# A change to a kernel

A Trainium2 kernel in raw Bass. Each change is traced through the code before it is run; then its result is given, and at the end why.

## The inputs

From the reference program:

~~~python
D_MODEL = 2048
BATCH = 1
SEQ = 256
DEPTH = 1
CHUNK = 64
D_MIX = D_MODEL
D_A = D_MIX // 2
D_B = D_MIX - D_A
GROUP_DIM = 64
N_GROUPS_A = D_A // GROUP_DIM
N_GROUPS_B = D_B // GROUP_DIM
CONV_A_WIDTH = 3
CONV_B_WIDTH = 31
D_IN = 3 * D_A + 2 * D_B
D_FF = 4 * D_MODEL
EPS = 1e-6
HEAD_DIM = 128
H_A = 4
H_B = 6
H_C = 6
N_HEADS = H_A + H_B + H_C
H_SOFT = H_B + H_C
MIX_WIDTH = N_HEADS * HEAD_DIM
N_BRANCH = 3
D_FF_2 = -(-(8 * D_MODEL) // (3 * 256)) * 256
Q_BLOCK = 128
MOBA_BLOCK = 256
MOBA_TOPK = 3
MOBA_Q_CHUNK = 32
DILATIONS = ((128, 1), (512, 4), (2048, 16))
BAND_BLOCK = 128
N_BUCKETS = 32
MAX_DISTANCE = 2048
RMS_EPS = 1e-6
NEG_INF = -1e30
_drawn_inputs = setup_inputs
def setup_inputs(seed=0):
    out = dict(first_inputs(seed))
    for name, value in second_inputs(seed + 1).items():
        if name != "x":
            out[name + "_2"] = value
    return out
def setup_inputs(seed=0):
    import zlib
    import numpy as np
    out = dict(_drawn_inputs(seed))
    spreads = {}
    factors = {'ln_b_gain': 5.358,
     'ln_b_bias': 6.458,
     'mix_post_gain': 3.519,
     'mlp_pre_gain': 4.043,
     'mlp_post_gain': 4.452,
     'g_mix_2': 8.0,
     'q_gain_2': 8.0,
     'k_gain_2': 8.0,
     'g_ffn_2': 6.31}
    for name, (base, spread) in spreads.items():
        noise = np.random.default_rng([zlib.crc32(name.encode()), seed]).standard_normal(out[name].shape)
        drawn = base * np.exp(spread * noise) if base else spread * noise
        out[name] = __import__('jax').numpy.asarray(drawn.astype(out[name].dtype))
    for name, factor in factors.items():
        out[name] = (out[name] * factor).astype(out[name].dtype)
    return out
~~~

## The kernel

This version passes the check below. Parts that the changes do not touch are left out, as marked.

~~~python
from contextlib import ExitStack
import concourse.bass as bass
import numpy as np
from concourse import mybir
F32 = mybir.dt.float32
F32R = mybir.dt.float32r
U16 = mybir.dt.uint16
ACT = mybir.ActivationFunctionType
ALU = mybir.AluOpType
AX = mybir.AxisListType
P = 128
D = 2048
S = 256
TT = S // P
W = 512
NCH = D // W
RING = 4
KS = 2
KT = D // P
SPU = KT // KS
EPS = 1e-6
D_A = D // 2
K_A, K_B = 3, 31
# ... lines 24 to 28 left out
SUM_RING, ADD_RING = 4, 3
FF1 = 4 * D
FF2 = 5632
NH = 16
# ... lines 33 to 36 left out
G_MIXPRE, G_MLPPRE, G_MIX2, G_FFN2 = 0, 16, 32, 48
G_CBIAS, G_LNG, G_LNB, G_CONVA = 64, 72, 80, 88
# ... lines 39 to 41 left out
U_IN, U_OUT, U_MLP, U_QK, U_V, U_G0, U_B0, U_J, U_OUT2, U_FF = 0, 10, 14, 46, 54, 58, 61, 64, 82, 86
G_IN, G_OUT, G_MLP, G_QK, G_V, G_G0, G_B0, G_J, G_OUT2, G_FF = 0, 80, 112, 368, 432, 464, 488, 496, 592, 624
# ... lines 44 to 53 stand in the diff
def build_program(nc, t):
    ctx = ExitStack()
    with ctx:
        base = -(-nc.sbuf_base // 32) * 32
        ctx.enter_context(nc.sbuf_tensor("arena", [P, 207 * 256], F32))
        def at(name, kb, shape, dt=F32):
            return nc.alloc_sbuf_tensor_at(name, shape, dt, offset=base + int(kb * 1024))
# ... lines 61 to 67 left out
        a_hi = at("a_hi", 48, [P, KT, S], F32R)
        a_lo = at("a_lo", 64, [P, KT, S], F32R)
        b_hi = at("b_hi", 80, [P, KT, S], F32R)
        b_lo = at("b_lo", 96, [P, KT, S], F32R)
# ... lines 72 to 86 left out
        dg = at("dg", 170, [P, TT, P])
        yb = at("yb", 153.5, [P, CT, S])
        tap_sum = [at("tap_sum0", 88, [P, 4, S]), at("tap_sum1", 92, [P, 4, S]),
# ... lines 90 to 98 stand in the diff
        gain = at("gain", 176, [P, D])
        gate = at("gate", 176, [P, 3, TT, W])
        ev = at("ev", 188, [P, 2, TT, W])
        zz = at("zz", 196, [P, TT, W])
# ... lines 103 to 113 left out
        cols = at("cols", 201.5, [P, 3 * P])
# ... lines 115 to 120 left out
        qkg = at("qkg", 206.125, [P, 2 * NH])
# ... lines 122 to 131 left out
        tp = ps("tp", [P, 2, W])
# ... lines 133 to 139 left out
        evacuated = sem("evacuated")
        turned = sem("turned")
        split_hi = sem("split_hi")
        split_lo = sem("split_lo")
        took = sem("took")
        z_ready = sem("z_ready")
        planes_ready = sem("planes_ready")
        planes_turned = sem("planes_turned")
        join_done = sem("join_done")
# ... lines 149 to 166 left out
        h_ready = sem("h_ready")
# ... lines 168 to 188 left out
        wide_zero = sem("wide_zero")
# ... lines 190 to 194 left out
        w_in2 = t["w_in_2"][0].rearrange("(k p) n -> p k n", p=P)
        w_br = t["w_branch_2"][0].rearrange("(k p) n -> p k n", p=P)
        w_out2 = t["w_out_2"][0].rearrange("(k p) n -> p k n", p=P)
# ... lines 198 to 235 left out
        def _(sp):
            def load(s, g, src):
                ring = s % RING
                if g is not None:
                    sp.wait_ge(lo_ready, g - RING + 1)
# ... lines 241 to 252 stand in the diff
                sp.dma_start(h[:, :, c], x_v[:, :, c]).then_inc(x_in[c], 16)
                load(c, None, w_in[:, ks(c), IN_COLS[0]:IN_COLS[0] + W])
# ... lines 255 to 257 left out
            for r0, name, n in small:
                src = t[name][0]
                src = (src.rearrange("(c p) -> c p", p=P) if len(src.shape) == 1
                       else src.rearrange("k (c p) -> (k c) p", p=P))
                sp.dma_start(rows[r0:r0 + n, 0, :], src).then_inc(rows_in, 16)
            taps = t["conv_b_w"][0].rearrange("k (c p) -> (k c) p", p=P)
            for i in range(2):
                sp.dma_start(rows[0:124, 1 + i, :], taps[124 * i:124 * (i + 1), :]).then_inc(rows_in, 16)
            sp.dma_start(rows[0:H_SOFT, 3, :], t["q_gain_2"][0]).then_inc(rows_in, 16)
            sp.dma_start(rows[H_SOFT:2 * H_SOFT, 3, :], t["k_gain_2"][0]).then_inc(rows_in, 16)
            sp.dma_start(onehot[:, :], t["onehot"]).then_inc(line_in, 16)
            sp.dma_start(lmask[:, :], t["lmask"]).then_inc(line_in, 16)
            sp.dma_start(relb[:, :], t["rel_bias_2"]).then_inc(line_in, 16)
# ... lines 271 to 275 left out
            with sp.Fori(0, NCH // 2) as j:
                src = w_out[:, :, bass.ds(sp.snap(j * (2 * W)), 2 * W)]
                for i in range(2 * SPU):
                    part, unit, s = i // SPU, i // RING % 2, i % RING
                    load(i, G_OUT + j * (2 * SPU) + i,
                         src[:, ks(part * RING + s), unit * W:(unit + 1) * W])
            for b in range(FF1 // D):
# ... lines 283 to 323 stand in the diff
                            src = w_gu[:, ks(s), c0:c0 + W]
                        else:
                            c0 = (v - 2 * NCH) * W
                            src = w_dn2[:, b * KT + KS * s:b * KT + KS * s + KS, c0:c0 + W]
# ... lines 328 to 334 stand in the diff
                    load(g, g, w_gu[:, ks(s), c0:c0 + W])
            for j in range(NCH):
                for s in range(6):
                    g = G_DN3 + 6 * j + s
                    load(g, g, w_dn2[:, 2 * KT + KS * s:2 * KT + KS * s + KS, j * W:(j + 1) * W])
            for j in range(NCH):
                sp.wait_ge(h_ready, 3 * NCH + j + 1)
                sp.dma_start(out_v[:, :, j], h[:, :, j]).then_inc(out_stored, 16)
            sp.wait_ge(out_stored, 16 * NCH)
        @block.tensor
        def _(pe):
            def slots(g0, u, s_from, s_to, hi, lo, split0=None, n=SPU, k0=0, ring0=0, pair=0):
                if s_from == 0 and not (isinstance(u, int) and u < 2):
                    pe.wait_ge(evacuated, u - 1)
                for s in range(s_from, s_to):
                    if split0 is not None:
                        pe.wait_ge(split_lo, split0 + s + 1)
                    pe.wait_ge(lo_ready, g0 + (s + 1))
                    ring = (ring0 + s) % RING
                    for k in range(KS):
                        kt = k0 + KS * s + k
                        for tk in range(TT):
                            out = acc[:, pair, tk, :]
                            xh, xl = (part[:, kt, tk * P:(tk + 1) * P] for part in (hi, lo))
                            wh, wl = w_hi[:, ring, k, :], w_lo[:, ring, k, :]
                            nc.tensor.matmul(out, xh, wl, start=s == 0 and k == 0, stop=False)
                            nc.tensor.matmul(out, xh, wh, start=False, stop=False)
                            mm = nc.tensor.matmul(out, xl, wh, start=False,
                                                  stop=s == n - 1 and k == KS - 1)
                    mm.then_inc(slot_used, 1)
            def turn(src, need, free=None, banks=turn_banks[0]):
                pe.wait_ge(*need)
                for g in range(2):
                    if free is not None:
                        pe.wait_ge(free[0], free[1] + g)
                    for k in range(2):
                        for tk in range(TT):
                            c = (2 * g + k) * P
                            tr = nc.tensor.transpose(
                                banks[g][:, (2 * k + tk) * P:(2 * k + tk + 1) * P],
                                src[:, tk, c:c + P], ident[:, :])
                    tr.then_inc(turned, 1)
            def turn_residual(g, u, need, split0):
                for c in range(NCH):
                    free = (split_lo, split0 + 2 * c - 3) if c > 1 else None
# ... lines 380 to 440 left out
            def mlp_block(b, chunks_too):
# ... lines 442 to 450 left out
                for j in range(NCH):
                    gj = g + (NCH + j) * SPU
                    split0 = sp_ if j == 0 else None
                    slots(gj, u + (NCH + j), 0, SPU, b_hi, b_lo, split0=split0, pair=j % 2)
            mlp_block(0, True)
            for b in range(1, FF1 // D):
                mlp_block(b, False)
            turn_residual(G_QK, U_QK, [(h_ready, NCH + c + 1) for c in range(NCH)], S_N2)
            pe.wait_ge(split_lo, S_N2 + SPU)
            for i in range(NCH):
                for p_ in range(2):
# ... lines 462 to 468 stand in the diff
                return qkT[:, NH + n, :]
            def attend(n):
                if n < NH:
                    if n == 0:
                        pe.wait_ge(took, K_QK + 16)
# ... lines 474 to 520 left out
            def branches(g, u, ring0, pair0):
                s0 = 0
                for b, n in enumerate(BR_SLOTS):
                    slots(g + s0, u + b, 0, n, b_hi, b_lo, n=n, k0=KS * s0, ring0=ring0 + s0,
                          pair=(pair0 + b) % 2)
                    s0 += n
            pe.wait_ge(split_lo, S_O + NH)
            branches(G_B0, U_B0, 0, U_B0 % 2)
# ... lines 529 to 556 stand in the diff
                    kw = dict(split0=split0, n=down_slots, pair=j % 2, ring0=j * down_slots)
                    slots(gd + j * down_slots, ud + j, 0, 2, b_hi, b_lo, **kw)
                    if j == 0 and b == 2:
                        turn(zz, (z_ready, z + pairs))
                    slots(gd + j * down_slots, ud + j, 2, down_slots, b_hi, b_lo, **kw)
# ... lines 562 to 565 left out
        def _(act):
            def ticks(g0, s_from, s_to, ring0=0):
                for s in range(s_from, s_to):
                    ring = (ring0 + s) % RING
                    if isinstance(g0, int):
                        act.wait_ge(landed[ring], 16 * ((g0 + s) // RING + 1))
                        if g0 + s >= RING:
                            act.wait_ge(slot_used, g0 + s - RING + 1)
                    else:
                        act.wait_ge(landed[ring], g0 * 4 + 16 * (s // RING + 1))
                        act.wait_ge(slot_used, g0 + (s - RING + 1))
                    nc.scalar.activation(w_hi[:, ring], raw[:, ring], ACT.Copy).then_inc(hi_ready, 1)
            def evacuate(pair, used, dst, n=None, func=ACT.Copy):
# ... lines 579 to 582 left out
                for tk in range(TT):
                    a_ = nc.scalar.activation(dst[:, tk], acc[:, pair, tk], func,
                                              scale=rs[:, n, tk:tk + 1])
                a_.then_inc(evacuated, 1)
            def split(turned0, dst, k0, gain0=None, banks=turn_banks[0]):
                for g in range(2):
                    act.wait_ge(turned, turned0 + (g + 1))
                    if gain0 is None:
                        nc.scalar.activation(dst[:, bass.ds(k0 + 2 * g, 2), :].rearrange(
                            "p k s -> p (k s)"), banks[g], ACT.Copy).then_inc(split_hi, 1)
                        continue
                    for k in range(2):
                        kt = k0 + 2 * g + k
                        a_ = nc.scalar.activation(dst[:, kt, :], banks[g][:, k * S:(k + 1) * S],
# ... lines 597 to 616 stand in the diff
                        act.wait_ge(squared, before + (tk - 1))
                    nc.scalar.activation(junk[:, tk], src[:, tk], ACT.Square,
                                         accum_out=ssq[:, n, tk, c:c + 1]).then_inc(squared, 1)
# ... lines 620 to 629 left out
            def scale_taps():
                for i, (half_, k) in enumerate(SCALED):
                    act.wait_ge(took, 2 * half_ + 2)
                    p_ = i // 2
                    if i % 2 == 0:
                        dst = tap_sum[p_ % SUM_RING]
                        if p_ >= SUM_RING:
                            act.wait_ge(pair_added, p_ - SUM_RING + 1)
                    else:
                        dst = tap_add[p_ % ADD_RING]
# ... lines 640 to 642 left out
                    for q in range(4):
                        c = 4 * half_ + q
                        a_ = nc.scalar.activation(dst[:, q, :], gT[:, c, k:k + S],
# ... lines 646 to 657 left out
            def take_product(i):
                dst, pad, c0 = (gT, K_B - 1, 4 * i) if i < 2 else (cvT, K_A - 1, 4 * (i - 2))
# ... lines 660 to 666 left out
            for u in range(10):
# ... lines 668 to 692 left out
                if u >= 8:
                    for g in range(2):
                        act.wait_ge(ya, 2 * (u - 8) + g + 1)
                        k0 = 4 * (u - 8) + 2 * g
# ... lines 697 to 699 left out
            for c in range(CT):
                if c % 4 == 0:
                    act.wait_ge(ln_dve, 6 + c // 4)
                nc.scalar.activation(yb[:, c, :], convb[:, c, :], ACT.Silu,
                                     scale=cols[:, G_LNG + c:G_LNG + c + 1],
# ... lines 705 to 711 left out
            for j in range(NCH):
# ... lines 713 to 722 left out
                act.wait_ge(evacuated, U_OUT + j + 1)
                squares(1, j, ev[:, j % 2], 8 + 2 * j)
            def residual(n, g, turned0, gain0, before):
# ... lines 726 to 730 left out
                for c in range(NCH):
                    squares(n, c, h[:, :, c], before + 2 * c)
            residual(2, G_MLP, T_N1, G_MLPPRE, 16)
            def mlp_block(b, last=False):
                g = G_MLP + b * (2 * NCH * SPU)
# ... lines 736 to 743 stand in the diff
                    first = isinstance(b, int) and b + j == 0
                    unit_ticks(j, RING if first else 0, SPU)
                    act.wait_ge(rs_ok, 3)
                    act.wait_ge(z_ready, b * NCH + (4 + j))
                    act.wait_ge(ev_read, b * NCH + 4)
                    evacuate(j % 2, g + (j + 1) * SPU, ev[:, j % 2], 2)
                for j in range(NCH):
                    unit_ticks(NCH + j, 0, SPU - (last and j == NCH - 1))
                    act.wait_ge(z_ready, b * NCH + 8)
# ... lines 753 to 761 left out
            with act.Fori(0, NCH) as i:
                for p_ in range(2):
                    g = G_QK + i * (2 * SPU) + p_ * SPU
                    ticks(g, SPU, SPU + RING)
                    act.wait_ge(rs_ok, 5)
# ... lines 767 to 779 stand in the diff
                    act.wait_ge(att_dve, att_dve_at["sum", n - 1])
                    nc.scalar.activation(x0[:, :], x0[:, :], ACT.Exp).then_inc(att_act, 1)
                elif H_STICK < n <= NH:
                    act.wait_ge(turned, T_ATT + n)
                    act.wait_ge(valued, n - 1)
                    nc.scalar.activation(pT[:, :], tp[:, (n - 1) % 2, 0:3 * P], ACT.Copy
                                         ).then_inc(took, 1)
                if n >= 2:
                    act.wait_ge(valued, n - 1)
                    nc.scalar.activation(b_hi[:, n - 2, :], po[:, 0:S], ACT.Copy).then_inc(split_hi, 1)
# ... lines 790 to 818 left out
            def merge(g, mstep0, z0, pair0):
                s0 = 0
                for b, n in enumerate(BR_SLOTS):
                    ticks(g, RING + s0, RING + s0 + n)
                    s0 += n
                    act.wait_ge(z_ready, z0)
                    if b == 2:
                        act.wait_ge(mstep, mstep0 + 1)
                    p_ = (pair0 + b) % 2
                    evacuate(p_, g + s0, ev[:, p_])
            for b in range(3):
                act.wait_ge(evacuated, U_B0)
                nc.scalar.activation(gate[:, b], gate[:, b], ACT.Sigmoid).then_inc(gated, 1)
            merge(G_B0, 0, 28, U_B0 % 2)
# ... lines 833 to 863 stand in the diff
                    act.wait_ge(rs_ok, 6)
                    if j % 2 == 0:
                        act.wait_ge(z_ready, z + j // 2)
# ... lines 867 to 872 left out
                for j in range(NCH):
# ... lines 874 to 881 left out
                    act.wait_ge(z_ready, z + pairs)
                    if j > 1:
                        if last:
                            act.wait_ge(h_ready, 3 * NCH + j - 1)
# ... lines 886 to 892 stand in the diff
        def _(dve):
            def tick(g0, s, ring0=0):
                ring = (ring0 + s) % RING
                dve.wait_ge(hi_ready, g0 + (s + 1))
                nc.vector.tensor_tensor(w_lo[:, ring], raw[:, ring], w_hi[:, ring].bitcast(F32),
                                        ALU.subtract).then_inc(lo_ready, 1)
            def ticks(g0, s_from, s_to):
                for s in range(s_from, s_to):
                    tick(g0, s)
            def split(split0, hi, lo, k0, gain0=None, banks=turn_banks[0]):
                for g in range(2):
                    dve.wait_ge(split_hi, split0 + (g + 1))
                    if gain0 is None:
                        hi_, lo_ = (x[:, bass.ds(k0 + 2 * g, 2), :].rearrange("p k s -> p (k s)")
                                    for x in (hi, lo))
                        nc.vector.tensor_tensor(lo_, banks[g], hi_.bitcast(F32), ALU.subtract
                                                ).then_inc(split_lo, 1)
                        continue
                    for k in range(2):
                        kt = k0 + 2 * g + k
                        v = nc.vector.scalar_tensor_tensor(
                            lo[:, kt, :], banks[g][:, k * S:(k + 1) * S],
# ... lines 915 to 932 stand in the diff
                dve.wait_ge(ssum, 2 * n + 1)
                nc.vector.tensor_scalar(ms[:, n, :], ms[:, n, :], 1.0 / D, EPS, ALU.mult, ALU.add
                                        ).then_inc(ssum, 1)
            nc.vector.memset(qkg[:, :], 1.0).then_inc(step0, 1)
            dve.wait_ge(cols_T, 1)
            nc.vector.tensor_copy(cols[:, 0:KT], sc[:, 0:KT]).then_inc(cols_ok, 1)
# ... lines 939 to 1127 left out
            mean_square(2, 24)
            def mlp_block(b, last=False):
                g, u = G_MLP + b * (2 * NCH * SPU), U_MLP + b * (2 * NCH)
# ... lines 1131 to 1137 stand in the diff
                    first = isinstance(b, int) and b + j == 0
                    unit_ticks(j, RING if first else 0, SPU)
                    dve.wait_ge(evacuated, u + (j + 1))
                    if first:
                        dve.wait_ge(turned, T_N1)
                    else:
# ... lines 1144 to 1150 stand in the diff
                    unit_ticks(NCH + j, 0, SPU - (last and j == NCH - 1))
                    if last and j:
                        dve.wait_ge(squared, b * (2 * NCH) + (24 + 2 * j))
                        gained(j - 1)
                    dve.wait_ge(evacuated, u + (NCH + j + 1))
# ... lines 1156 to 1163 left out
            mean_square(3, 56)
            residual(3, G_QK, S_N2, G_MIX2, True)
            mean_square(4, 64)
            with dve.Fori(0, NCH) as i:
                for p_ in range(2):
# ... lines 1169 to 1175 stand in the diff
                                            ).then_inc(qstep, 1)
                    dve.wait_ge(qstep, v0 + 1)
                    nc.vector.reduce_sum(qss[:, :], heads, AX.X).then_inc(qstep, 1)
                    dve.wait_ge(qstep, v0 + 2)
                    nc.vector.tensor_scalar(qms[:, :], qss[:, :], 1.0 / P, EPS, ALU.mult, ALU.add
                                            ).then_inc(qstep, 1)
                    tick(g, SPU + RING)
                    dve.wait_ge(qpool, i * 2 + (p_ + 1))
# ... lines 1184 to 1189 stand in the diff
                    v.then_inc(att_dve, 1)
                def behind(stage, m):
                    dve.wait_ge(att_dve, att_dve_at[stage, m])
# ... lines 1193 to 1195 left out
                if 1 <= n <= H_STICK:
                    dve.wait_ge(turned, T_ATT + n)
                    step(nc.vector.tensor_tensor(x0[:, :], x1[:, :], tp[:, (n - 1) % 2, 0:3 * P],
                                                 ALU.add))
                if n >= 2:
                    dve.wait_ge(split_hi, S_O + n - 1)
# ... lines 1202 to 1225 left out
                elif n < NH:
# ... lines 1227 to 1249 left out
                    dve.wait_ge(turned, T_ATT + n)
                    for i, (a_, b_) in enumerate(parts):
                        step(nc.vector.tensor_scalar(x2[:, a_:b_], x1[:, a_:b_], rden[:, i:i + 1],
                                                     None, ALU.mult))
            for u in range(U_V, U_B0):
                for s in range(RING if u == U_V else 0, SPU):
# ... lines 1256 to 1262 stand in the diff
                    s0 += n
# ... lines 1264 to 1269 stand in the diff
                    nc.vector.tensor_tensor(e_, gate[:, b], e_, ALU.mult).then_inc(mstep, 1)
# ... lines 1271 to 1305 stand in the diff
                    if j % 2 == 0:
                        continue
                    dve.wait_ge(evacuated, u + (j + 1))
                    dve.wait_ge(planes_ready, 2 * X_FF + b * (2 * NCH) + (j - 1))
                    nc.vector.tensor_tensor(zz[:, :, :], ev[:, 0], ev[:, 1], ALU.mult
                                            ).then_inc(z_ready, 1)
# ... lines 1312 to 1319 stand in the diff
                        ticks(g, RING + s0, RING + s0 + 3)
                        lo_of(pairs - 1)
# ... lines 1322 to 1325 left out
                    dve.wait_ge(evacuated, u + (2 * pairs + j + 1))
                    if last:
                        dve.wait_ge(folded, j + 1)
                        nc.vector.tensor_tensor(h[:, :, j], h[:, :, j], ev[:, j % 2], ALU.add
                                                ).then_inc(h_ready, 1)
# ... lines 1331 to 1338 stand in the diff
        def _(pool):
            nc.gpsimd.memset(mean_w[:, :], 1.0 / D_A)
# ... lines 1341 to 1347 left out
            def root(n):
                pool.wait_ge(ssum, 2 * n + 2)
                nc.gpsimd.tensor_tensor(rs[:, n, :], ms[:, n, :], half[:, :], ALU.pow
                                        ).then_inc(rs_ok, 1)
# ... lines 1352 to 1368 left out
            for m in range(H_SOFT):
                pool.wait_ge(evacuated, U_MLP + m + 2)
# ... lines 1371 to 1374 left out
            root(4)
            with pool.Fori(0, NCH) as i:
                for p_ in range(2):
                    pool.wait_ge(qstep, i * 6 + (NCH + 3 * p_ + 3))
                    nc.gpsimd.tensor_tensor(
# ... lines 1380 to 1386 stand in the diff
            pool.wait_ge(line_out, 16 * (H_SOFT + 1))
            for m in range(H_SOFT):
                if m >= 2:
# ... lines 1390 to 1398 stand in the diff
    far = np.minimum(16 + np.floor(np.log(d / 16) / np.log(2048 / 16) * 16).astype(np.int64), 31)
    bucket = np.where(dist < 16, np.maximum(dist, 0), far)
# ... lines 1401 to 1431 left out
~~~

## The check

Each version is built for the chip and then run in the instruction-level simulator with its race detector on. The run must end, and the outputs must be finite and agree with the reference within bounds. A version can fail by a data race, a semaphore race, a deadlock, NaN or inf, wrong values, a read of memory that it has not written, or a refusal by the build. The simulator fills memory that was never written with NaN and refuses most reads of bytes that still belong to an earlier tile.

## Change 1, to the kernel above

~~~diff
--- before.py
+++ after.py
@@ -44,10 +44,10 @@
 G_FF3 = G_FF + 192
 G_DN3 = G_FF3 + 48
 G_END = G_DN3 + 24
-T_X, T_IN, T_N1, T_N2, T_QK, T_ATT, T_M, T_N3, T_FF = 0, 8, 20, 28, 36, 52, 68, 76, 84
+T_X, T_IN, T_N1, T_N2, T_ATT, T_FF = 0, 8, 20, 28, 36, 52
 S_X, S_YA, S_YB, S_N1, S_MLP, S_N2, S_O, S_M, S_N3, S_FF = 0, 8, 12, 16, 24, 56, 64, 80, 88, 96
 K_QK, K_ATT = 8, 24
-X_MLP, X_FF = 0, 16
+X_MLP, X_QK, X_M, X_N3, X_FF = 0, 16, 24, 28, 32
 IN_COLS = [3 * D_A, 4 * D_A, 3 * D_A + W, 4 * D_A + W, D_A, 2 * D_A, D_A + W, 2 * D_A + W, 0, W]
 ATT_SLOTS = (7, 11, 15, 18, 22, 25, 27, 30, 32, 35, 37, 39, 42, 44, 47, 49, 52, 54)
 BR_SLOTS = (H_STICK // KS, H_BLOCK // KS, H_DIL // KS)
@@ -90,9 +90,11 @@
                    at("tap_sum2", 104, [P, 4, S]), at("tap_sum3", 108, [P, 4, S])]
         tap_add = [at("tap_add0", 124, [P, 4, S]), at("tap_add1", 171, [P, 4, S]),
                    at("tap_add2", 184, [P, 4, S])]
-        planes = at("planes", 144, [P, TT, 2, W], U16)
-        planesT = at("planesT", 148, [P, 2, 4, S], U16)
-        joined = at("joined", 152, [P, 4, S])
+        planes, planesT, joined = {}, {}, {}
+        for stage, kb in (("ff", 144), ("qk", 176), ("mix", 112)):
+            planes[stage] = at(f"planes_{stage}", kb, [P, TT, 2, W], U16)
+            planesT[stage] = at(f"planesT_{stage}", kb + 4, [P, 2, 4, S], U16)
+            joined[stage] = at(f"joined_{stage}", kb + 8, [P, 4, S])
         qkT = at("qkT", 144, [P, 2 * NH, S])
         m_hi = at("m_hi", 144, [P, KT, S], F32R)
         m_lo = at("m_lo", 160, [P, KT, S], F32R)
@@ -241,12 +243,12 @@
                 sp.dma_start(raw[:, ring, 0:src.shape[1]], src).then_inc(landed[ring], 16)
             def ks(s):
                 return slice(KS * s, KS * s + KS)
-            def turn_planes(n):
+            def turn_planes(n, stage):
                 for tk in range(TT):
                     sp.wait_ge(planes_ready, 2 * n + tk + 1)
                     sp.dma_start(
-                        planesT.rearrange("p t k s -> p (t k) s")[:, :, tk * P:(tk + 1) * P],
-                        planes[:, tk].rearrange("p t c -> p (t c)"), transpose=True
+                        planesT[stage].rearrange("p t k s -> p (t k) s")[:, :, tk * P:(tk + 1) * P],
+                        planes[stage][:, tk].rearrange("p t c -> p (t c)"), transpose=True
                     ).then_inc(planes_turned, 16)
             sp.dma_start(ident[:, :], t["ident"]).then_inc(ident_in, 16)
             for c in range(NCH):
@@ -283,41 +285,47 @@
                 g = G_MLP + b * (2 * NCH * SPU)
                 for v in range(2 * NCH):
                     if 0 <= v - 2 < NCH:
-                        turn_planes(X_MLP + b * NCH + v - 2)
+                        turn_planes(X_MLP + b * NCH + v - 2, "ff")
                     for s in range(SPU):
                         c0 = v % NCH * W
                         src = (w_up[:, ks(s), b * D + c0:b * D + c0 + W] if v < NCH
                                else w_down[:, b * KT + KS * s:b * KT + KS * s + KS, c0:c0 + W])
                         load(s, g + v * SPU + s, src)
-            with sp.Fori(0, 3 * NCH) as j:
-                src = w_in2[:, :, bass.ds(sp.snap(j * W), W)]
+            for v in range(3 * NCH):
                 for s in range(SPU):
-                    load(s, G_QK + j * SPU + s, src[:, ks(s)])
+                    if s == 2 and 2 <= v < 2 * NCH + 2:
+                        turn_planes(X_QK + v - 2, "qk")
+                    load(s, G_QK + v * SPU + s, w_in2[:, ks(s), v * W:(v + 1) * W])
             for b in range(3):
                 for s in range(SPU):
                     g = G_G0 + b * SPU + s
                     load(g, g, w_in2[:, ks(s), (3 + b) * D:(3 + b) * D + W])
             for s in range(SPU):
                 load(s, G_B0 + s, w_br[:, ks(s), 0:W])
-            with sp.Fori(1, NCH) as j:
+            for j in range(1, NCH):
                 g = G_J - 4 * SPU + j * (4 * SPU)
-                col = sp.snap((j - 1) * W)
                 for b in range(3):
-                    src = w_in2[:, :, (3 + b) * D + W:(4 + b) * D][:, :, bass.ds(col, W)]
                     for s in range(SPU):
-                        load(s, g + (b * SPU + s), src[:, ks(s)])
-                src = w_br[:, :, W:][:, :, bass.ds(col, W)]
+                        if (b, s) == (1, 1):
+                            turn_planes(X_M + j - 1, "mix")
+                        c0 = (3 + b) * D + j * W
+                        load(s, g + (b * SPU + s), w_in2[:, ks(s), c0:c0 + W])
                 for s in range(SPU):
-                    load(s, g + (3 * SPU + s), src[:, ks(s)])
-            with sp.Fori(0, NCH) as j:
-                src = w_out2[:, :, bass.ds(sp.snap(j * W), W)]
+                    load(s, g + (3 * SPU + s), w_br[:, ks(s), j * W:(j + 1) * W])
+            for j in range(NCH):
                 for s in range(SPU):
-                    load(s, G_OUT2 + j * SPU + s, src[:, ks(s)])
+                    if (j, s) == (1, 1):
+                        turn_planes(X_M + 3, "mix")
+                    if j > 1 and s == 0:
+                        turn_planes(X_N3 + j - 2, "mix")
+                    load(s, G_OUT2 + j * SPU + s, w_out2[:, ks(s), j * W:(j + 1) * W])
             for b in range(2):
                 g = G_FF + b * (3 * NCH * SPU)
                 for v in range(3 * NCH):
+                    if b == 0 and v < 2:
+                        turn_planes(X_N3 + 2 + v, "mix")
                     if v % 2 and 3 <= v < 2 * NCH + 3:
-                        turn_planes(X_FF + b * NCH + (v - 3) // 2)
+                        turn_planes(X_FF + b * NCH + (v - 3) // 2, "ff")
                     for s in range(SPU):
                         if v < 2 * NCH:
                             c0 = v % 2 * FF2 + b * D + v // 2 * W
@@ -328,7 +336,7 @@
                         load(s, g + v * SPU + s, src)
             for j in range(6):
                 if j in (3, 5):
-                    turn_planes(X_FF + 2 * NCH + (j - 3) // 2)
+                    turn_planes(X_FF + 2 * NCH + (j - 3) // 2, "ff")
                 for s in range(SPU):
                     g = G_FF3 + j * SPU + s
                     c0 = 2 * D + (j // 2) * W + (j % 2) * FF2
@@ -462,7 +470,6 @@
                     g, u = G_QK + i * (2 * SPU) + p_ * SPU, U_QK + i * 2 + p_
                     slots(g, u, SPU - 2, SPU, a_hi, a_lo, pair=p_)
                     slots(g + SPU, u + 1, 0, SPU - 2, a_hi, a_lo, pair=p_ ^ 1)
-                    turn(zz, (z_ready, i * 2 + (21 + p_)), (took, i * 4 + (K_QK + 2 * p_ - 1)))
             def q_of(n):
                 return qkT[:, n, :]
             def k_of(n):
@@ -529,28 +536,17 @@
             for j in range(1, NCH):
                 g, u = G_J - 4 * SPU + j * (4 * SPU), U_J - 6 + j * 6
                 for b in range(3):
-                    slots(g + b * SPU, u + b, 0, 2, a_hi, a_lo, pair=b % 2)
-                    if b == 0:
-                        turn(zz, (z_ready, j + 28), (split_lo, S_M - 3 + j * 2))
-                    slots(g + b * SPU, u + b, 2, SPU, a_hi, a_lo, pair=b % 2)
+                    slots(g + b * SPU, u + b, 0, SPU, a_hi, a_lo, pair=b % 2)
                 branches(g + 3 * SPU, u + 3, 0, 1)
             for j in range(NCH):
                 split0 = S_M if j == 0 else None
-                slots(G_OUT2 + j * SPU, U_OUT2 + j, 0, 2, m_hi, m_lo, split0=split0, pair=j % 2)
-                if j == 0:
-                    turn(zz, (z_ready, 32), (split_lo, S_M + 5))
-                else:
-                    turn(h[:, :, j - 1, :], (h_ready, 2 * NCH + j), (split_lo, S_N3 + 2 * j - 3))
-                slots(G_OUT2 + j * SPU, U_OUT2 + j, 2, SPU, m_hi, m_lo, split0=split0, pair=j % 2)
+                slots(G_OUT2 + j * SPU, U_OUT2 + j, 0, SPU, m_hi, m_lo, split0=split0, pair=j % 2)
             def ff_block(b, pairs, down_slots):
                 g, u = G_FF + b * (3 * NCH * SPU), U_FF + b * (3 * NCH)
                 z, sp_ = 32 + b * NCH, S_FF + b * (2 * NCH)
                 for j in range(2 * pairs):
                     split0 = S_N3 if b == 0 and j == 0 else None
-                    slots(g + j * SPU, u + j, 0, 2, a_hi, a_lo, split0=split0, pair=j % 2)
-                    if split0 is not None:
-                        turn(h[:, :, 3, :], (h_ready, 3 * NCH), (split_lo, S_N3 + 5))
-                    slots(g + j * SPU, u + j, 2, SPU, a_hi, a_lo, split0=split0, pair=j % 2)
+                    slots(g + j * SPU, u + j, 0, SPU, a_hi, a_lo, split0=split0, pair=j % 2)
                 gd, ud = g + 2 * pairs * SPU, u + 2 * pairs
                 for j in range(NCH):
                     split0 = sp_ if j == 0 else None
@@ -597,20 +593,28 @@
                                                   ACT.Copy,
                                                   scale=cols[:, gain0 + kt:gain0 + kt + 1])
                     a_.then_inc(split_hi, 1)
-            def join_planes(n, lo_done, dst, k0):
+            def join_planes(n, stage, free):
                 act.wait_ge(planes_turned, 32 * (n + 1))
-                act.wait_ge(split_lo, lo_done)
+                act.wait_ge(*free)
                 for q in range(2):
                     nc.scalar.activation(
-                        joined[:, 2 * q:2 * q + 2, :].rearrange("p k s -> p (k s)").bitcast(
+                        joined[stage][:, 2 * q:2 * q + 2, :].rearrange("p k s -> p (k s)").bitcast(
                             U16).rearrange("p (s t) -> p t s", t=2),
-                        planesT[:, :, 2 * q:2 * q + 2, :].rearrange("p t k s -> p t (k s)"),
+                        planesT[stage][:, :, 2 * q:2 * q + 2, :].rearrange("p t k s -> p t (k s)"),
                         ACT.Copy).then_inc(join_done, 1)
+            def round_joined(n, stage, dst, k0, gain0=None):
                 for q in range(2):
                     act.wait_ge(join_done, 2 * n + q + 1)
-                    nc.scalar.activation(dst[:, k0 + 2 * q:k0 + 2 * q + 2, :],
-                                         joined[:, 2 * q:2 * q + 2, :], ACT.Copy
-                                         ).then_inc(split_hi, 1)
+                    if gain0 is None:
+                        nc.scalar.activation(dst[:, bass.ds(k0 + 2 * q, 2), :],
+                                             joined[stage][:, 2 * q:2 * q + 2, :], ACT.Copy
+                                             ).then_inc(split_hi, 1)
+                        continue
+                    for k in (2 * q, 2 * q + 1):
+                        a_ = nc.scalar.activation(dst[:, k0 + k, :], joined[stage][:, k, :],
+                                                  ACT.Copy,
+                                                  scale=cols[:, gain0 + k0 + k:gain0 + k0 + k + 1])
+                    a_.then_inc(split_hi, 1)
             def squares(n, c, src, before):
                 for tk in range(TT):
                     if not (isinstance(before, int) and before + tk < 2):
@@ -736,8 +740,9 @@
                 def unit_ticks(v, s_from, s_to):
                     if 1 <= v <= NCH:
                         ticks(g, RING + v * SPU, RING + v * SPU + 3)
-                        join_planes(X_MLP + b * NCH + (v - 1), S_MLP + b * (2 * NCH) + 2 * (v - 1),
-                                    b_hi, 4 * (v - 1))
+                        n = X_MLP + b * NCH + (v - 1)
+                        join_planes(n, "ff", (split_lo, S_MLP + b * (2 * NCH) + 2 * (v - 1)))
+                        round_joined(n, "ff", b_hi, 4 * (v - 1))
                         s_from = 3
                     ticks(g, RING + v * SPU + s_from, RING + v * SPU + s_to)
                 for j in range(NCH):
@@ -767,13 +772,16 @@
                     act.wait_ge(z_ready, i * 2 + (20 + p_))
                     evacuate(p_, g + SPU, ev[:, p_], 4)
                     ticks(g, SPU + RING, 2 * SPU)
+                    n = X_QK + i * 2 + p_
+                    join_planes(n, "qk", (took, i * 4 + (K_QK + 2 * p_)))
                     for q in range(2):
-                        act.wait_ge(turned, T_QK + 2 * p_ + q + 1 + i * 4)
+                        act.wait_ge(join_done, 2 * n + q + 1)
                         for k in range(2):
                             head = i * 8 + (4 * p_ + 2 * q + k)
                             a_ = nc.scalar.activation(
                                 qkT[:, bass.ds(head, 1), :].rearrange("p k s -> p (k s)"),
-                                tp[:, q, k * S:(k + 1) * S], ACT.Copy, scale=qkg[:, bass.ds(head, 1)])
+                                joined["qk"][:, 2 * q + k, :], ACT.Copy,
+                                scale=qkg[:, bass.ds(head, 1)])
                         a_.then_inc(took, 1)
             def attend(n):
                 if 1 <= n <= H_STICK:
@@ -833,31 +841,41 @@
             with act.Fori(1, NCH) as j:
                 g = G_J - 4 * SPU + j * (4 * SPU)
                 for b in range(3):
-                    ticks(g, RING + b * SPU, RING + b * SPU + 2)
+                    ticks(g, RING + b * SPU, RING + b * SPU + 3)
                     if b == 0:
-                        split(T_M - 2 + j * 2, m_hi, j * 4 - 4)
-                    ticks(g, RING + b * SPU + 2, RING + (b + 1) * SPU)
+                        join_planes(X_M - 1 + j, "mix", (split_lo, S_M - 2 + j * 2))
+                        round_joined(X_M - 1 + j, "mix", m_hi, j * 4 - 4)
+                    ticks(g, RING + b * SPU + 3, RING + (b + 1) * SPU)
                     act.wait_ge(z_ready, j + 28)
                     evacuate(b % 2, g + (b + 1) * SPU, gate[:, b], 4, ACT.Sigmoid)
                 merge(g + 3 * SPU, j * 4, j + 28, 1)
+            def turn_mid(c):
+                join_planes(X_N3 + c, "mix", (split_lo, S_M + 8 + 2 * c))
+                round_joined(X_N3 + c, "mix", a_hi, 4 * c, G_FFN2)
+                squares(5, c, h[:, :, c], 64 + 2 * c)
             for j in range(NCH):
                 g = G_OUT2 + j * SPU
-                ticks(g, RING, RING + 2)
+                ticks(g, RING, RING + 3)
                 if j == 0:
-                    split(T_M + 6, m_hi, 12)
-                ticks(g, RING + 2, RING + SPU)
+                    join_planes(X_M + 3, "mix", (split_lo, S_M + 6))
+                    round_joined(X_M + 3, "mix", m_hi, 12)
+                else:
+                    turn_mid(j - 1)
+                ticks(g, RING + 3, RING + SPU)
                 act.wait_ge(z_ready, 32)
                 if j > 1:
                     act.wait_ge(h_ready, 2 * NCH + j - 1)
                 evacuate(j % 2, g + SPU, ev[:, j % 2])
-                split(T_N3 + 2 * j, a_hi, 4 * j, G_FFN2)
-                squares(5, j, h[:, :, j], 64 + 2 * j)
             def ff_block(g, b, pairs, down_slots, last):
                 z, r = 32 + b * NCH, 4 + 16 + b * NCH
                 def join(n):
-                    join_planes(X_FF + b * NCH + n, S_FF + b * (2 * NCH) + 2 * n, b_hi, 4 * n)
+                    join_planes(X_FF + b * NCH + n, "ff",
+                                (split_lo, S_FF + b * (2 * NCH) + 2 * n))
+                    round_joined(X_FF + b * NCH + n, "ff", b_hi, 4 * n)
                 for j in range(2 * pairs):
                     ticks(g, RING + j * SPU, RING + j * SPU + 3)
+                    if b == 0 and j == 0:
+                        turn_mid(3)
                     if j and j % 2 == 0:
                         join(j // 2 - 1)
                     ticks(g, RING + j * SPU + 3, RING + (j + 1) * SPU)
@@ -886,7 +904,7 @@
                         else:
                             act.wait_ge(ev_read, r + (j - 1))
                     evacuate(j % 2, g + s0, ev[:, j % 2])
-            with act.Fori(0, 2) as b:
+            for b in range(2):
                 ff_block(G_FF + b * (3 * NCH * SPU), b, NCH, SPU, False)
             ff_block(G_FF3, 2, 3, 6, True)
         @block.vector
@@ -915,18 +933,26 @@
                             cols[:, gain0 + kt:gain0 + kt + 1], hi[:, kt, :].bitcast(F32),
                             ALU.mult, ALU.subtract)
                     v.then_inc(split_lo, 1)
-            def part_planes(n, z):
-                dve.wait_ge(z_ready, z)
+            def part_planes(stage, src, ready):
+                dve.wait_ge(*ready)
                 for tk in range(TT):
-                    nc.vector.tensor_copy(planes[:, tk], zz[:, tk].bitcast(U16).rearrange(
+                    nc.vector.tensor_copy(planes[stage][:, tk], src[:, tk].bitcast(U16).rearrange(
                         "p (c t) -> p t c", t=2)).then_inc(planes_ready, 1)
-            def split_joined(split0, hi, lo, k0):
+            def split_joined(split0, stage, hi, lo, k0, gain0=None):
                 for q in range(2):
                     dve.wait_ge(split_hi, split0 + (q + 1))
-                    nc.vector.tensor_tensor(lo[:, k0 + 2 * q:k0 + 2 * q + 2, :],
-                                            joined[:, 2 * q:2 * q + 2, :],
-                                            hi[:, k0 + 2 * q:k0 + 2 * q + 2, :].bitcast(F32),
-                                            ALU.subtract).then_inc(split_lo, 1)
+                    if gain0 is None:
+                        nc.vector.tensor_tensor(lo[:, bass.ds(k0 + 2 * q, 2), :],
+                                                joined[stage][:, 2 * q:2 * q + 2, :],
+                                                hi[:, bass.ds(k0 + 2 * q, 2), :].bitcast(F32),
+                                                ALU.subtract).then_inc(split_lo, 1)
+                        continue
+                    for k in (2 * q, 2 * q + 1):
+                        v = nc.vector.scalar_tensor_tensor(
+                            lo[:, k0 + k, :], joined[stage][:, k, :],
+                            cols[:, gain0 + k0 + k:gain0 + k0 + k + 1],
+                            hi[:, k0 + k, :].bitcast(F32), ALU.mult, ALU.subtract)
+                    v.then_inc(split_lo, 1)
             def mean_square(n, count):
                 dve.wait_ge(squared, count)
                 nc.vector.reduce_sum(ms[:, n, :], ssq[:, n], AX.X).then_inc(ssum, 1)
@@ -1131,7 +1157,8 @@
                 def unit_ticks(v, s_from, s_to):
                     if 1 <= v <= NCH:
                         ticks(g, RING + v * SPU, RING + v * SPU + 3)
-                        split_joined(S_MLP + b * (2 * NCH) + 2 * (v - 1), b_hi, b_lo, 4 * (v - 1))
+                        split_joined(S_MLP + b * (2 * NCH) + 2 * (v - 1), "ff", b_hi, b_lo,
+                                     4 * (v - 1))
                         s_from = 3
                     ticks(g, RING + v * SPU + s_from, RING + v * SPU + s_to)
                 for j in range(NCH):
@@ -1144,7 +1171,7 @@
                         dve.wait_ge(planes_ready, 2 * X_MLP + b * (2 * NCH) + 2 * j)
                     nc.vector.scalar_tensor_tensor(zz[:, :, :], ev[:, j % 2], 0.0, ev[:, j % 2],
                                                    ALU.max, ALU.mult).then_inc(z_ready, 1)
-                    part_planes(X_MLP + b * NCH + j, b * NCH + (4 + j + 1))
+                    part_planes("ff", zz, (z_ready, b * NCH + (4 + j + 1)))
                 if isinstance(b, int) and b == 0:
                     dve.wait_ge(wide_zero, 1)
                 for j in range(NCH):
@@ -1169,7 +1196,7 @@
                     g = G_QK + i * (2 * SPU) + p_ * SPU
                     ticks(g, SPU, SPU + RING)
                     dve.wait_ge(evacuated, U_QK + p_ + 1 + i * 2)
-                    dve.wait_ge(turned, T_QK + 2 * p_ + i * 4)
+                    dve.wait_ge(planes_ready, i * 4 + (2 * X_QK + 2 * p_))
                     heads = zz.rearrange("p t (g d) -> p (t g) d", d=P)
                     v0 = i * 6 + (NCH + 3 * p_)
                     nc.vector.tensor_tensor(zz[:, :, :], ev[:, p_], ev[:, p_], ALU.mult
@@ -1184,6 +1211,7 @@
                     nc.vector.tensor_tensor(heads, ev[:, p_].rearrange("p t (g d) -> p (t g) d", d=P),
                                             qrs[:, :].unsqueeze(2).to_broadcast([P, 8, P]), ALU.mult
                                             ).then_inc(z_ready, 1)
+                    part_planes("qk", zz, (z_ready, i * 2 + (21 + p_)))
                     ticks(g, SPU + RING + 1, 2 * SPU)
             def attend(n):
                 def step(v):
@@ -1256,7 +1284,7 @@
                     tick(G_V + (u - U_V) * SPU, RING + s)
                     for n in att_points(u, s):
                         attend(n)
-            def merge(g, u, mstep0, pair0):
+            def merge(g, u, mstep0, pair0, j):
                 s0 = 0
                 for b, n in enumerate(BR_SLOTS):
                     ticks(g, RING + s0, RING + s0 + n)
@@ -1264,6 +1292,7 @@
                     e_ = ev[:, (pair0 + b) % 2]
                     dve.wait_ge(evacuated, u + (b + 1))
                     if b == 0:
+                        dve.wait_ge(planes_ready, j * 2 + 2 * X_M)
                         nc.vector.tensor_tensor(zz[:, :, :], gate[:, b], e_, ALU.mult
                                                 ).then_inc(mstep, 1)
                         continue
@@ -1271,35 +1300,41 @@
                     dve.wait_ge(mstep, mstep0 + 2 * b)
                     v = nc.vector.tensor_tensor(zz[:, :, :], zz[:, :, :], e_, ALU.add)
                     v.then_inc(*((z_ready, 1) if b == 2 else (mstep, 1)))
+                part_planes("mix", zz, (z_ready, j + 29))
             dve.wait_ge(gated, 3)
-            merge(G_B0, U_B0, 0, U_B0 % 2)
+            merge(G_B0, U_B0, 0, U_B0 % 2, 0)
             with dve.Fori(1, NCH) as j:
                 g, u = G_J - 4 * SPU + j * (4 * SPU), U_J - 6 + j * 6
                 for b in range(3):
-                    ticks(g, RING + b * SPU, RING + b * SPU + 2)
+                    ticks(g, RING + b * SPU, RING + b * SPU + 3)
                     if b == 0:
-                        split(S_M - 2 + j * 2, m_hi, m_lo, j * 4 - 4)
-                    ticks(g, RING + b * SPU + 2, RING + (b + 1) * SPU)
-                merge(g + 3 * SPU, u + 3, j * 4, 1)
+                        split_joined(S_M - 2 + j * 2, "mix", m_hi, m_lo, j * 4 - 4)
+                    ticks(g, RING + b * SPU + 3, RING + (b + 1) * SPU)
+                merge(g + 3 * SPU, u + 3, j * 4, 1, j)
             for j in range(NCH):
                 g = G_OUT2 + j * SPU
-                ticks(g, RING, RING + 2)
+                ticks(g, RING, RING + 3)
                 if j == 0:
-                    split(S_M + 6, m_hi, m_lo, 12)
-                ticks(g, RING + 2, RING + SPU)
+                    split_joined(S_M + 6, "mix", m_hi, m_lo, 12)
+                else:
+                    split_joined(S_N3 + 2 * j - 2, "mix", a_hi, a_lo, 4 * j - 4, G_FFN2)
+                ticks(g, RING + 3, RING + SPU)
                 dve.wait_ge(evacuated, U_OUT2 + j + 1)
                 nc.vector.tensor_tensor(h[:, :, j], h[:, :, j], ev[:, j % 2], ALU.add
                                         ).then_inc(h_ready, 1)
-                split(S_N3 + 2 * j, a_hi, a_lo, 4 * j, G_FFN2)
-            mean_square(5, 72)
+                part_planes("mix", h[:, :, j], (h_ready, 2 * NCH + j + 1))
             def ff_block(g, u, b, pairs, down_slots, last):
                 def lo_of(n):
-                    split_joined(S_FF + b * (2 * NCH) + 2 * n, b_hi, b_lo, 4 * n)
+                    split_joined(S_FF + b * (2 * NCH) + 2 * n, "ff", b_hi, b_lo, 4 * n)
                 for j in range(2 * pairs):
                     ticks(g, RING + j * SPU, RING + j * SPU + 3)
+                    if b == 0 and j == 0:
+                        split_joined(S_N3 + 6, "mix", a_hi, a_lo, 12, G_FFN2)
                     if j and j % 2 == 0:
                         lo_of(j // 2 - 1)
                     ticks(g, RING + j * SPU + 3, RING + (j + 1) * SPU)
+                    if b == 0 and j == 0:
+                        mean_square(5, 72)
                     if last and 1 <= j <= NCH:
                         nc.vector.tensor_tensor(h[:, :, j - 1], h[:, :, j - 1], wide[:, :, j - 1],
                                                 ALU.add).then_inc(folded, 1)
@@ -1312,8 +1347,10 @@
                     if last and j == 2 * pairs - 1:
                         split(S_FF + b * (2 * NCH) + (j - 1), b_hi, b_lo, 2 * (j - 1))
                     else:
-                        part_planes(X_FF + b * NCH + j // 2, b * NCH + (32 + j // 2 + 1))
+                        part_planes("ff", zz, (z_ready, b * NCH + (32 + j // 2 + 1)))
                 s0 = 2 * pairs * SPU
+                if b == 0:
+                    dve.wait_ge(wide_zero, 2)
                 for j in range(NCH):
                     hi_ = RING + s0 + down_slots - (RING if last and j == NCH - 1 else 0)
                     if j == 0 and not last:
@@ -1331,8 +1368,7 @@
                     else:
                         nc.vector.tensor_tensor(wide[:, :, j], wide[:, :, j], ev[:, j % 2], ALU.add
                                                 ).then_inc(ev_read, 1)
-            dve.wait_ge(wide_zero, 2)
-            with dve.Fori(0, 2) as b:
+            for b in range(2):
                 ff_block(G_FF + b * (3 * NCH * SPU), U_FF + b * (3 * NCH), b, NCH, SPU, False)
             ff_block(G_FF3, U_FF + 6 * NCH, 2, 3, 6, True)
         @block.gpsimd
@@ -1380,7 +1416,7 @@
                         qrs[:, :], qms[:, :],
                         qexp[:, bass.ds(i * 2 + p_, 1), :].rearrange("p u g -> p (u g)"),
                         ALU.pow).then_inc(qpool, 1)
-            pool.wait_ge(turned, T_ATT)
+            pool.wait_ge(planes_ready, 2 * X_M)
             pool.dma_start(cnt[:, :], t["cnt"]).then_inc(consts_in, 16)
             pool.dma_start(past[:, :], t["past"]).then_inc(consts_in, 16)
             pool.dma_start(tri[:, :], t["tri"]).then_inc(consts_in, 16)
@@ -1390,9 +1426,9 @@
                     pool.wait_ge(att_dve, att_dve_at["logits", H_STICK + m - 2])
                 src = bass.AP(t["skew_dram"].tensor, m * P * LINE + P - 1, [[LINE - 1, P], [1, S]])
                 pool.dma_start(bias[:, m % 2, :], src).then_inc(bias_in[m % 2], 16)
-            pool.wait_ge(evacuated, U_B0 + 1)
+            root(5)
+            pool.wait_ge(split_lo, S_N3 + 8)
             nc.gpsimd.memset(wide[:, :, :, :], 0.0).then_inc(wide_zero, 1)
-            root(5)
 def tables():
     dist = 255 - np.arange(LINE)
     d = np.maximum(dist, 1).astype(np.float64)
~~~

### Trace

1. Hunks in order:
 - Stage constants: T_QK, T_M and T_N3 go; X_QK, X_M and X_N3 come in.
 - `planes`, `planesT`, `joined` become dicts: "ff" at 144 KiB, "qk" at 176, "mix" at 112.
 - SP: `turn_planes` takes a stage. The QK, J and OUT2 Fori loops are unrolled with transposes inside.
 - PE: `turn` calls leave QK, J, OUT2 and the first FF unit.
 - ACT: `join_planes` is split from `round_joined`, which gains a scale form. QK reads `joined["qk"]`, `turn_mid` is new, and FF is unrolled.
 - DVE: `part_planes` and `split_joined` take stages. `mean_square(5, 72)` moves into FF, and the `wide_zero` wait moves later.
 - Pool: a wait changes to `planes_ready`, `root(5)` comes earlier, and the `wide` memset waits on `split_lo`.

2. Do the plane counts agree? MLP makes 4·4 = 16, QK 8, merges 4 and residual 4, giving bases 0, 16, 24, 28, 32. `planes_ready` rises by 2 each: 32 before QK, 48 before merge 0, 64 before FF. DVE waits `j * 2 + 2 * X_M` = 48 at j=0, and FF at j=1, b=0 waits 64. `planes_turned` rises by 32 per n, matching `32 * (n + 1)`. Counts agree.

3. `turned`: T_N2 = 28 plus 8 gives 36 = T_ATT, and attention's 16 give 52 = T_FF. The four removed call sites supplied 16 + 8 + 8 counts, and the old constants 52 and 84 fall to 36 and 52, which is 32 less in total. The remaining `turn(zz, (z_ready, z + pairs))` follows.

4. Bytes. Each stage uses 4 + 4 + 4 KiB. "qk" spans 176–188, over `gain` (176–184), `gate` (176–188) and `tap_add2`. `gain` is last read in `residual(3, ...)`, before the QK loop. `gate` is first evacuated in U_G0 units, after `took` reaches 24. "qk" stays clear of `qkT` at 144–176, `ev` at 188 and `zz` at 196. "mix" spans 112–124, between `b_lo` and `tap_add0`. The addresses of `wide`, the attention values and the constants are left out; the waits for `wide` and the constants are traced in step 10.

5. QK, n = 0. ACT does `ticks(g, SPU, SPU + RING)`, evacuates, ticks unit 1 slots 4..7, then joins. DVE lo-ticks slot 4, writes `zz`, and parts it under z_ready 21. SP turns n=0 at v=2, s=2, after loading relative slot 17, which needs 14 relative lo ticks (slots 0..13). DVE makes slot 13 after `part_planes`, and ACT makes its hi before joining. No cycle. The last, n=7, is at v=9, admitted by `v < 2 * NCH + 2` = 10.

6. Can DVE overwrite `planes["qk"]` while DMA n-1 reads it? DVE trip n first waits for `hi_ready` ticks that ACT issues after join n-1, which waited for `planes_turned` at its full count. The Trainium skill's DMA page says the full increment means that the data landed. ACT also passed both `join_done` waits before those ticks, so the `planesT` reads are finished before SP's next transpose. `joined["qk"]` is guarded by `took` at `i * 4 + (K_QK + 2 * p_)`: 8, 10, ..., 22. Ordered.

7. J loop, j = 1. SP at (1,1) has issued load g+8, which needs lo of g+4. ACT and DVE tick g+4, 5, 6 before join 24. Merge 0 ticks only through g+3, already loadable. `planes_ready` 50 comes from the end of merge 0. The free wait is `split_lo` 80 at j=1, 82 at j=2, 84 at j=3, two per join. `zz` is rewritten at the next merge after planes_ready 50, so its reads are over. Columns match: old `(3+b)D + W + (j-1)W` equals `(3+b)D + jW`.

8. OUT2. At j=0, ticks 4, 5, 6 need PE slots 0..2, wanting S_M+1..3, which exist. X_M+3 supplies S_M+7 and +8 for slots 6 and 7. SP turns it at (1,1) after load 8, needing lo of slot 4. At j=1, `turn_mid(0)` needs the transpose issued after load 15, which needs lo of slot 12; both engines tick 12..14 first. At j=3, `turn_mid(2)` needs the one at FF v=0, after load 31, needing lo of 28, ticked. `a_hi` is overwritten only after the J units using it were evacuated.

9. FF b=0, j=0. PE slots 0..5 need `split_lo` to 94, already made; slots 6 and 7 need 95 and 96 from `turn_mid(3)`. SP turns X_N3+3 at v=1 after load g+7, needing lo of g+3. ACT's three ticks need PE slots 0..2. Does the later mean square block PE? `squares(5, 3, ...)` brings `squared` to 72; DVE then computes ms, Pool's `root(5)` waits ssum 12, and ACT waits rs_ok 6 after its ticks. Nothing in that chain needs the first FF evacuation. The old Pool order, memset before root, would not cycle either, since split_lo 96 precedes it.

10. Pool. `planes_ready` 48 follows the last QK read of `zz`, replacing the old proof by the last PE turn. It does not prove the last "qk" transpose finished; that would matter only for constants inside 176–188. Those addresses are not printed, but U_G0 evacuations write all that area as `gate` during attention, so constants living through it would not sit there. The `wide` memset waits for `split_lo` 96, after the last DVE read of `joined["mix"]`, hence after every mix transpose and ACT read. DVE waits `wide_zero` 2 before its first FF accumulation.

11. Plane buffer reuse in mix: each `part_planes` follows `split_joined` of the previous n, whose `split_hi` wait stands behind the transpose and both joins. Operands: `h[:, :, j][:, tk]` is a contiguous [128, 512] fp32 row, so the U16 view has 1024 elements and splits into (512, 2). SP alone issues these transposes, so the skill's warning on two transposing streams is not met. U16 values convert through fp32 exactly.

12. Gains: `turn_mid` uses `gain0 + k0 + k` with k0 = 4c, and DVE uses the same columns 48..63. ACT writes hi = round(gain·joined) and DVE takes gain·joined minus hi. `split_hi` counts two per chunk in both forms. In unrolled FF, integer g0 gives `16 * ((g0 + s) // RING + 1)`, equal to the register form since g0 is a multiple of 4.

13. Forecast: no deadlock, count error or unordered pair follows from the printed lines. The riskiest new access is `planes["qk"]` rewritten without a turn wait, closed by the `hi_ready` ticks behind `act.wait_ge(planes_turned, 32 * (n + 1))`. Residual risk lies in unprinted addresses. A pass is expected.

Verdict before the run: it passes the check (chance of passing: 80 in 100).

### Result

The version passed the check. It also gave the right result on a Trainium2 chip.

## Why change 1 passed

A near version deadlocked:

~~~text
DeadlockException: Deadlock detected!
simulate(): machine quiescent with 31 timeline(s) still parked — deadlock:
  core 0 I-10881: parked on SemWait { wait: SyncWait { sync_type: semaphore, id: 105, ant_name: Some("lo_ready"), wait_mode: sem_ge_imm, wait_value: Some(629), wait_reg: None }, receive_overhead_ns: 29 }
  core 0 I-1608: parked on SemWait { wait: SyncWait { sync_type: semaphore, id: 105, ant_name: Some("lo_ready"), wait_mode: sem_ge_imm, wait_value: Some(629), wait_reg: None }, receive_overhead_ns: 0 }
[cut]
~~~

From that version to this one:

~~~diff
--- before.py
+++ after.py
@@ -1350,4 +1350,6 @@
                         part_planes("ff", zz, (z_ready, b * NCH + (32 + j // 2 + 1)))
                 s0 = 2 * pairs * SPU
+                if b == 0:
+                    dve.wait_ge(wide_zero, 2)
                 for j in range(NCH):
                     hi_ = RING + s0 + down_slots - (RING if last and j == NCH - 1 else 0)
@@ -1367,5 +1369,4 @@
                         nc.vector.tensor_tensor(wide[:, :, j], wide[:, :, j], ev[:, j % 2], ALU.add
                                                 ).then_inc(ev_read, 1)
-            dve.wait_ge(wide_zero, 2)
             for b in range(2):
                 ff_block(G_FF + b * (3 * NCH * SPU), U_FF + b * (3 * NCH), b, NCH, SPU, False)
~~~

The riskiest spot is where DVE waits for Pool's second zeroing of `wide`. Pool runs `root(5)`, which waits for `ssum` 12, then `pool.wait_ge(split_lo, S_N3 + 8)`, 96, then the memset. After change 1 both come from DVE inside `ff_block` at b=0, j=0: `split_joined(S_N3 + 6, ...)` gives `split_lo` 96, and `mean_square(5, 72)` brings `ssum` to 12.

The near version kept `dve.wait_ge(wide_zero, 2)` before the FF loop. DVE waited for Pool, and Pool waited for work behind that wait. The message fits: OUT2 ticks end at `lo_ready` 616 + 12 = 628. The first FF tick makes 629, which PE slot 4 (624 + 4 + 1) and SP's load 632 (632 - 3) need. The two printed waits are likely those; the cut message names no Pool or DVE wait.

The passing version waits under `if b == 0:` after the gate/up units and before the first add into `wide`. In the kernel before the change the early wait was safe: the memset waited only for `evacuated` at `U_B0 + 1`, and `mean_square(5, 72)` stood before the wait. The rule comes from the code: a wait must not precede, on its own queue, the increment that its signaller needs.

The trace in hindsight. The forecast was right. Steps 9 and 10 together hold the deciding facts: step 9 finds that the chain "needs" no FF evacuation, and step 10 that DVE waits for `wide_zero` 2 before accumulating. Neither follows what an earlier wait would do, and step 13 names a different access as riskiest.

Step 3 miscounts: the diff removes five `turn` call sites, not four (one in QK, one in J, two in OUT2, one in the first FF unit). Its 16 + 8 + 8 counts are right, so the new constants stand.

Step 8 is false twice. "after load 15, needing" should end in slot 11, not "lo of slot 12": the wait is 15 - 3 = 12 lo counts, slots 0 to 11. Likewise load 31 needs slot 27, not "lo of 28". Both were ticked earlier still, so its conclusion stands.

Steps 4 and 10 rest on left-out lines for the lifetimes of `gain`, `gate` and the Pool constants; the simulator and chip passes showed no fault there.

To carry over. When a change moves the increments that another engine needs before it signals, as here into the first `ff_block`, check that the wait for that signal does not stand before them on the same queue.
